# A change to a kernel

A Trainium2 kernel in raw Bass. Each change is traced through the code before it is run; then its result is given, and at the end why.

## The inputs

From the reference program:

~~~python
D_MODEL = 2048
BATCH = 1
SEQ = 256
DEPTH = 1
N_MIXERS = 4
HEAD_DIM = 128
N_HEADS = D_MODEL // HEAD_DIM
Q_BLOCK = 128
EPS = 1e-6
FOX_FGATE_BIAS = 2.0
MLA_Q_RANK = 512
MLA_KV_RANK = 512
MLA_NOPE = 128
MLA_ROPE = 64
MLA_V = 128
ROPE_THETA = 10000.0
SGU_CHUNK = 128
SGU_WIDTH = D_MODEL
SGU_GROUP_DIM = 128
SGU_GROUPS = SGU_WIDTH // SGU_GROUP_DIM
D_FF = 5632
CONV_WIDTH = 3
MIX_WIDTH = D_MODEL
GLA_HEADS = 4
GLA_DV = MIX_WIDTH // 2 // GLA_HEADS
GLA_DK = GLA_DV // 2
GLA_GATE_RANK = 16
GLA_GATE_TAU = 16.0
GLA_CHUNK = 64
DIL_HEADS = 8
DIL_DH = (MIX_WIDTH - GLA_HEADS * GLA_DV) // DIL_HEADS
DIL_PATTERNS = ((128, 1), (512, 4), (2048, 16))
DIL_BLOCK = 128
REL_BUCKETS = 32
REL_MAX_DIST = 2048
FFN_HIDDEN = -(-8 * D_MODEL // (3 * 256)) * 256
RMS_EPS = 1e-6
NEG_INF = -1e30
N_IN = sum(SPLIT_SIZES)
_drawn_inputs = setup_inputs
def setup_inputs(seed=0):
    out = dict(first_inputs(seed))
    for name, value in second_inputs(seed + 1).items():
        if name != "x":
            out[name + "_2"] = value
    return out
def setup_inputs(seed=0):
    import zlib
    import numpy as np
    out = dict(_drawn_inputs(seed))
    spreads = {}
    factors = {'ffn_conv_b': 6.395,
     'norm1_g_2': 3.772,
     'gla_gate_b_2': 3.881,
     'gla_onorm_g_2': 8.0,
     'q_norm_g_2': 8.0,
     'k_norm_g_2': 8.0,
     'norm2_g_2': 12.734,
     'rel_bias_2': 5.687}
    for name, (base, spread) in spreads.items():
        noise = np.random.default_rng([zlib.crc32(name.encode()), seed]).standard_normal(out[name].shape)
        drawn = base * np.exp(spread * noise) if base else spread * noise
        out[name] = __import__('jax').numpy.asarray(drawn.astype(out[name].dtype))
    for name, factor in factors.items():
        out[name] = (out[name] * factor).astype(out[name].dtype)
    return out
~~~

## The kernel

This version passes the check below. Parts that the changes do not touch are left out, as marked.

~~~python
from contextlib import ExitStack
import numpy as np
import concourse.bass as bass
from concourse import mybir
F32 = mybir.dt.float32
F32R = mybir.dt.float32r
BF16 = mybir.dt.bfloat16
I32 = mybir.dt.int32
ALU = mybir.AluOpType
ACT = mybir.ActivationFunctionType
AX_X = mybir.AxisListType.X
P = 128
S = 256
# ... lines 14 to 23 left out
FOX_HEADS = 16
GLA_HEADS = 4
DIL_HEADS = 8
# ... lines 27 to 29 left out
HEAD_UNITS = 6
GLA_UNITS = 12
# ... lines 32 to 35 left out
TOEPLITZ = 384
# ... lines 37 to 59 left out
def build(nc, wstream, xt, vectors, identity, dist_onehot, rel_bias, gate_w2, scan_keep, gla_mask, fox_mask, out):
    with ExitStack() as ctx:
# ... lines 62 to 103 left out
        decay_row = put("decay_row", [P, FOX_HEADS, S])
# ... lines 105 to 120 left out
        dist_sb = put("dist_sb", [REL_BUCKETS + 1, TOEPLITZ])
        rel_sb = put("rel_sb", [REL_BUCKETS + 1, DIL_HEADS])
        dist_bias = put("dist_bias", [DIL_HEADS, TOEPLITZ])
        put, at_tab = place(at_tables)
        toeplitz = put("toeplitz", [P, DIL_HEADS, S])
        eb = put("eb", [P, GLA_HEADS, S])
        enb = put("enb", [P, GLA_HEADS, S])
        assert at_tab[0] <= at_tables + FOX_HEADS * S * 4
# ... lines 129 to 143 left out
        put, at_z = place(at_tables + FOX_HEADS * S * 4)
# ... lines 145 to 149 left out
        assert at_z[0] <= at_gla
        dist_dram = nc.dram_tensor("dist_scratch", [DIL_HEADS, P, TOEPLITZ], F32)
        decay_dram = nc.dram_tensor("decay_scratch", [FOX_HEADS, S], F32)
        def bank(name):
            return ctx.enter_context(nc.psum_tensor(name, [P, 512], F32))
        acc = [bank(f"acc{i}") for i in range(4)]
        b_mean, b_score, b_turn, b_val = bank("b_mean"), bank("b_score"), bank("b_turn"), bank("b_val")
        raw_landed = [sem(f"raw_landed{i}") for i in range(RING)]
        hi_ready, lo_ready, unit_used = sem("hi_ready"), sem("lo_ready"), sem("unit_used")
        chunk_out, chunk_folded = sem("chunk_out"), sem("chunk_folded")
        x_landed = [sem(f"x_landed{i}") for i in range(RING)]
        vec_landed, consts_landed, tables_landed, toeplitz_landed = (sem("vec_landed"), sem("consts_landed"), sem("tables_landed"),
                                                                     sem("toeplitz_landed"))
        setup_done, bias_made, bias_out, bias_stored = sem("setup_done"), sem("bias_made"), sem("bias_out"), sem("bias_stored")
        xs_hi_ready, xs_ready, sq_ready, sumsq = sem("xs_hi_ready"), sem("xs_ready"), sem("sq_ready"), sem("sumsq")
        mean_ready, ln_ready, rstd_ready = sem("mean_ready"), sem("ln_ready"), sem("rstd_ready")
        f_step, f_act, decay_out, decay_stored, decay_landed = (sem("f_step"), sem("f_act"), sem("decay_out"),
                                                                sem("decay_stored"), sem("decay_landed"))
        qk_sq, qk_mean, qk_ln, qk_rstd, qk_scaled, qk_ready = (sem("qk_sq"), sem("qk_mean"), sem("qk_ln"), sem("qk_rstd"),
                                                               sem("qk_scaled"), sem("qk_ready"))
        v_turned, v_ready, scores_ready = sem("v_turned"), sem("v_ready"), sem("scores_ready")
        bias_added, row_max, neg_max, exp_ready, row_inv, probs_ready = (
            sem("bias_added"), sem("row_max"), sem("neg_max"), sem("exp_ready"), sem("row_inv"), sem("probs_ready"))
        probs_turned, probs_t_ready, head_ready = sem("probs_turned"), sem("probs_t_ready"), sem("head_ready")
        head_copied, mix_hi_ready, mix_ready = sem("head_copied"), sem("mix_hi_ready"), sem("mix_ready")
        gate_pre, gate_step, gate_act, gate_ready = sem("gate_pre"), sem("gate_step"), sem("gate_act"), sem("gate_ready")
        g_qk_ready, g_intra, g_intra_ready, g_kd_ready = sem("g_qk_ready"), sem("g_intra"), sem("g_intra_ready"), sem("g_kd_ready")
        g_vturned, g_v_ready, g_cs, g_states, g_out = sem("g_vturned"), sem("g_v_ready"), sem("g_cs"), sem("g_states"), sem("g_out")
        g_ss, g_lns, g_rstd, g_on_ready, g_turned = sem("g_ss"), sem("g_lns"), sem("g_rstd"), sem("g_on_ready"), sem("g_turned")
        g_silu_ready, g_gated, g_hi, g_mixed = sem("g_silu_ready"), sem("g_gated"), sem("g_hi"), sem("g_mixed")
        tap0, taps, gate_val, silu_ready, hid_ready, hid_hi_ready, hid_split = (
            sem("tap0"), sem("taps"), sem("gate_val"), sem("silu_ready"), sem("hid_ready"), sem("hid_hi_ready"), sem("hid_split"))
        out_stored = sem("out_stored")
        def column(name, c=0):
            return vec[:, bass.ds(COL[name][0] + c, 1)]
        class Layer:
            def __init__(self, n):
                self.n = n
                self.unit_in = U_LAYER * n
                self.unit_heads = self.unit_in + 2
                self.unit_out = self.unit_in + U_IN
                self.unit_up = self.unit_out + U_OUT
                self.unit_down = self.unit_up + U_UP
                self.chunk_in = C_LAYER * n
                self.chunk_heads = self.chunk_in + 1
                self.chunk_out = self.chunk_in + IN_CHUNKS
                self.chunk_up = self.chunk_out + KC
                self.chunk_down = self.chunk_up + 2 * FC
        L0, L1 = Layer(0), Layer(1)
        UNIT_DIL = L1.unit_heads + GLA_HEADS * GLA_UNITS
        CHUNK_DIL = L1.chunk_heads + GLA_HEADS * 6
        class Heads:
            def __init__(self, kind, n, unit0, chunk0, count0, mix0):
                self.kind, self.n, self.unit0, self.chunk0, self.count0, self.mix0 = kind, n, unit0, chunk0, count0, mix0
            def pos(self, i):
                return Pos(self.unit0, 2 * HEAD_UNITS, i)
        FOX = Heads("fox", FOX_HEADS, L0.unit_heads, L0.chunk_heads, 0, 0)
        DIL = Heads("dil", DIL_HEADS, UNIT_DIL, CHUNK_DIL, FOX_HEADS, 2 * GLA_HEADS)
        block = ctx.enter_context(nc.Block())
        @block.sync
        def _(sp):
            def load(u, slot):
                sp.dma_start(raw[slot][:, :], wstream[u, :, :]).then_inc(raw_landed[slot], 16)
            for u in range(RING):
                c = slice(XQ * u, XQ * (u + 1))
                sp.dma_start(xres[:, c, :], xt[:, c, :]).then_inc(x_landed[u], 16)
                load(u, u)
            with sp.Fori(1, UNITS // RING) as lap:
                for slot in range(RING):
                    sp.wait_ge(lo_ready, RING * lap + slot - RING + 1)
                    load(RING * lap + slot, slot)
            sp.wait_ge(out_stored, 16 * KC)
        @block.gpsimd
        def _(pool):
            def bring(dst, src, done):
                pool.dma_start(dst, src).then_inc(done, 16)
            bring(ident[:, :], identity, consts_landed)
            bring(mask_sb[:, :], fox_mask, consts_landed)
            bring(dist_sb[:, :], dist_onehot, consts_landed)
            bring(rel_sb[0:REL_BUCKETS, :], rel_bias, consts_landed)
# ... lines 230 to 245 stand in the diff
            def unit(pos, k, blocks, x):
                slot = pos.slot(k)
                pe.wait_ge(lo_ready, pos.unit(k) + 1)
                for j, (bank_no, kc, first, last, late) in enumerate(blocks):
                    if late:
                        pe.wait_ge(*late)
                    w_hi = whi[slot][:, j * P:(j + 1) * P]
                    w_lo = wlo[slot][:, j * P:(j + 1) * P]
                    pe.matmul(acc[bank_no][:, :], w_hi, x[:, kc, :, :].rearrange("p a s -> p (a s)"), start=first, stop=False)
                    mm = pe.matmul(acc[bank_no][:, S:2 * S], w_lo, x[:, kc, 0, :], start=False, stop=last)
                mm.then_inc(unit_used, 1)
            def half(pos, k, bank_no, part, x, late=None):
                late = late or {}
                unit(pos, k, [(bank_no, 8 * part + j, part == 0 and j == 0, part == 1 and j == 7, late.get(8 * part + j))
                              for j in range(BLOCKS)], x)
            def whole(pos, k, bank_no, chunk):
                pe.wait_ge(chunk_out, chunk - 2)
                half(pos, k, bank_no, 0, xs)
                half(pos, k + 1, bank_no, 1, xs)
            def norm_mean(n):
                pe.wait_ge(sumsq, KC * (n + 1))
                if n % 2:
                    pe.wait_ge(head_copied, FOX_HEADS + n // 2 * DIL_HEADS)
                elif n:
                    pe.wait_ge(rstd_ready, n)
                pe.matmul(b_mean[:, 0:S], mean_d[:, :], sq_sum[:, :], start=True, stop=True).then_inc(mean_ready, 1)
            def head_mean(h):
                pe.wait_ge(qk_sq, 2 * h + 2)
                pe.matmul(b_mean[:, :], mean_h[:, :], sq_qk[:, :, :].rearrange("p a s -> p (a s)"),
                          start=True, stop=True).then_inc(qk_mean, 1)
            def head_scores(h, kind):
                pe.wait_ge(qk_ready, 2 * h + 2)
                for t in range(2):
                    mm = pe.transpose(b_val[:, t * P:(t + 1) * P], v_t[:, t * P:(t + 1) * P], ident[:, :])
                mm.then_inc(v_turned, 1)
                if kind == "fox":
                    pe.matmul(b_score[:, 0:P], ident_bf[:, :], maskneg_bf[:, :], start=True, stop=False)
                pe.matmul(b_score[:, 0:P], qk_n[:, 0, 0:P], qk_n[:, 1, 0:P], start=kind != "fox", stop=True)
                mm = pe.matmul(b_score[:, P:3 * P], qk_n[:, 0, P:S], qk_n[:, 1, :], start=True, stop=kind != "fox")
                if kind == "fox":
                    mm = pe.matmul(b_score[:, 2 * P:3 * P], ident_bf[:, :], maskneg_bf[:, :], start=False, stop=True)
                mm.then_inc(scores_ready, 1)
            def head_turn(h):
                pe.wait_ge(probs_ready, 2 * h + 2)
                for part, col in ((0, 0), (1, P), (2, 2 * P)):
                    mm = pe.transpose(b_turn[:, col:col + P], probs[:, part * P:(part + 1) * P], ident[:, :])
                mm.then_inc(probs_turned, 1)
            def head_values(h, means):
                pe.wait_ge(probs_t_ready, h + 1)
                pe.wait_ge(qk_rstd, means)
                pe.matmul(b_mean[:, 0:P], v_tok[:, 0, :], probs_t[:, 0:P], start=True, stop=True)
                pe.matmul(b_mean[:, P:S], v_tok[:, 0, :], probs_t[:, P:S], start=True, stop=False)
                pe.matmul(b_mean[:, P:S], v_tok[:, 1, :], probs_t[:, S:3 * P], start=False, stop=True).then_inc(head_ready, 1)
            def head(run, pos, h, k0, lag):
                n = run.count0 + h
                chunk = run.chunk0 + 3 * h
                whole_q = lambda part: half(pos, k0 + part, 1, part, xs)
                pe.wait_ge(chunk_out, chunk - 2)
                whole_q(0)
                whole_q(1)
                if lag >= 2:
                    head_values(n - 2, n)
                if lag >= 1:
                    head_scores(n - 1, run.kind)
                whole(pos, k0 + 2, 2, chunk + 1)
                pe.wait_ge(chunk_out, chunk)
                half(pos, k0 + 4, 3, 0, xs)
                if lag >= 1:
                    head_turn(n - 1)
                half(pos, k0 + 5, 3, 1, xs)
                if lag >= 2:
                    pe.wait_ge(head_copied, n - 1)
                head_mean(n)
            def gla_intra(g):
                pe.wait_ge(g_qk_ready, g + 1)
                for n in range(4):
                    r = GLA_CHUNK * (n % 2)
                    c = slice(GLA_CHUNK * n, GLA_CHUNK * (n + 1))
                    mm = pe.matmul(b_score[r:r + GLA_CHUNK, GLA_CHUNK * (n // 2):GLA_CHUNK * (n // 2 + 1)],
                                   g_kt[:, c], g_qt[:, c], start=True, stop=True)
# ... lines 326 to 429 left out
            def distance_biases():
                pe.wait_ge(consts_landed, 16 * 4)
                pe.wait_ge(setup_done, 1)
                pe.matmul(b_score[0:DIL_HEADS, 0:TOEPLITZ], rel_sb[:, :], dist_sb[:, :], start=True, stop=True).then_inc(bias_made, 1)
            for j in range(2):
                chunk = FOX.chunk0 + 3 * j
                for c, (k, bank_no) in enumerate(((0, 1), (2, 2), (4, 3))):
                    if chunk + c - 2 >= 1:
                        pe.wait_ge(chunk_out, chunk + c - 2)
                    half(Pos(L0.unit_heads), HEAD_UNITS * j + k, bank_no, 0, xs)
# ... lines 440 to 444 left out
                    half(Pos(L0.unit_heads), HEAD_UNITS * j + k + 1, bank_no, 1, xs)
# ... lines 446 to 450 left out
            with pe.Fori(1, FOX_HEADS // 2) as i:
                for j in range(2):
                    head(FOX, FOX.pos(i), 2 * i + j, HEAD_UNITS * j, 2)
            project(L0, FOX)
            up(L0)
            down(L0)
# ... lines 457 to 468 left out
            for c in range(6):
                pe.wait_ge(chunk_out, L1.chunk_heads + c - 2)
                for part in range(2):
                    k = 2 * c + part
                    half(Pos(L1.unit_heads), k, 1 + c % 3, part, xs)
# ... lines 474 to 481 left out
            with pe.Fori(1, GLA_HEADS) as g:
                gla_head(g, Pos(L1.unit_heads, GLA_UNITS, g))
            for j in range(2):
                chunk = DIL.chunk0 + 3 * j
                n = DIL.count0 + j
                for c in range(3):
                    pe.wait_ge(chunk_out, chunk + c - 2)
                    for part in range(2):
                        k = 2 * c + part
                        half(Pos(DIL.unit0), HEAD_UNITS * j + k, 1 + c, part, xs)
# ... lines 492 to 501 left out
            with pe.Fori(1, DIL_HEADS // 2) as i:
                for j in range(2):
                    head(DIL, DIL.pos(i), 2 * i + j, HEAD_UNITS * j, 2)
# ... lines 505 to 508 left out
        def _(act):
            def split_hi(pos, k):
# ... lines 511 to 513 left out
                if pos.per or pos.base + k >= RING:
                    act.wait_ge(unit_used, pos.unit(k) - RING + 1)
# ... lines 516 to 572 left out
            def gla_step(g, s, chunk, lag, own=True):
# ... lines 574 to 584 left out
                if s == 3 and lag:
                    act.wait_ge(g_gated, g)
                    act.activation(mix[:, bass.ds(2 * g - 2, 2), 0, :], g_of[:, :, :], ACT.Copy).then_inc(g_hi, 1)
# ... lines 588 to 625 left out
            def forget_gates():
                act.wait_ge(f_step, 3)
                act.activation(f_exp[0:FOX_HEADS, :], f_negabs[0:FOX_HEADS, :], ACT.Exp).then_inc(f_act, 1)
                act.wait_ge(f_act, 1)
                act.activation(f_ln[0:FOX_HEADS, :], f_exp[0:FOX_HEADS, :], ACT.Ln, bias=1.0).then_inc(f_act, 1)
            def softmax_heads(run, extra):
                for j in range(2):
                        for s in range(HEAD_UNITS):
                            if s == 0 and j:
                                head_rstd(run.count0)
                            split_hi(run.pos(0), HEAD_UNITS * j + s)
                            extra.get((j, s), lambda: None)()
                            head_step(run, run.count0 + j, run.mix0 + j, s, run.chunk0 + 3 * j, j)
                with act.Fori(1, run.n // 2) as i:
                    for j in range(2):
                        h = 2 * i + j
                        for s in range(HEAD_UNITS):
                            if s == 0:
                                head_rstd(run.count0 + h - 1)
                            split_hi(run.pos(i), HEAD_UNITS * j + s)
# ... lines 646 to 711 left out
            def down(layer):
                down_turn(layer, Pos(layer.unit_down), 0, True)
                down_turn(layer, Pos(layer.unit_down + U_DOWN // 2), 1, False)
            softmax_heads(FOX, {(0, 0): lambda: norm_rstd(0), (0, 2): forget_gates})
            project(L0, FOX)
            up(L0)
            down(L0)
            for s in range(2):
                split_hi(Pos(L1.unit_in), s)
                if s == 0:
                    residual(2, KC - 1, L1.chunk_in - 1)
            norm_rstd(2)
            def gate_logs():
                act.wait_ge(gate_step, 2)
                act.activation(g_t[:, :, :], g_t[:, :, :], ACT.Exp).then_inc(gate_act, 1)
                act.wait_ge(gate_act, 1)
                act.activation(g_t[:, :, :], g_t[:, :, :], ACT.Ln, bias=1.0).then_inc(gate_act, 1)
            def decays():
                act.wait_ge(gate_step, 5)
                act.activation(eb[:, :, :], g_l[:, :, :], ACT.Exp, scale=-1.0 / GLA_TAU).then_inc(gate_ready, 1)
                act.activation(enb[:, :, :], g_l[:, :, :], ACT.Exp, scale=1.0 / GLA_TAU).then_inc(gate_ready, 1)
            for s in range(GLA_UNITS):
                split_hi(Pos(L1.unit_heads), s)
                if s == 3:
                    gate_logs()
                if s == 5:
                    decays()
                gla_step(0, s, L1.chunk_heads, False)
            with act.Fori(1, GLA_HEADS) as g:
                for s in range(GLA_UNITS):
                    split_hi(Pos(L1.unit_heads, GLA_UNITS, g), s)
                    gla_step(g, s, L1.chunk_heads + 6 * g, True)
            softmax_heads(DIL, {(0, s): (lambda s=s: gla_step(GLA_HEADS, s, CHUNK_DIL, True, False)) for s in range(HEAD_UNITS)})
            project(L1, DIL)
            up(L1)
            down(L1)
            down_chunk(L1, 1, 7)
        @block.vector
        def _(dve):
            def split_lo(pos, k):
                k += AHEAD
                slot = pos.slot(k)
                dve.wait_ge(hi_ready, pos.unit(k) + 1)
                dve.tensor_tensor(wlo[slot][:, :], raw[slot][:, :], whi[slot][:, :], ALU.subtract).then_inc(lo_ready, 1)
            def fold(rows, bank_no, chunk):
                if not isinstance(chunk, int) or chunk:
                    dve.wait_ge(chunk_out, chunk)
                dve.tensor_reduce(folded_t[0:rows, :], acc[bank_no][0:rows, :].rearrange("p (a s) -> p s a", a=2),
                                  AX_X, ALU.add).then_inc(chunk_folded, 1)
                dve.wait_ge(chunk_folded, chunk + 1)
            def add_residual(pos, k, c, chunk, bank_no):
                dve.wait_ge(unit_used, pos.unit(k))
                fold(P, bank_no, chunk)
                dve.tensor_tensor(xres[:, c, :], folded_t[:, :], xres[:, c, :], ALU.add).then_inc(chunk_out, 1)
            def norm_chunk(n, c, par, chunk_no):
                norm_lo(n, c, chunk_no)
                norm_sum(c, par, chunk_no)
            def norm_lo(n, c, chunk_no):
                dve.wait_ge(xs_hi_ready, chunk_no + 1)
                dve.scalar_tensor_tensor(out=xs[:, c, 1, :], in0=xres[:, c, :], scalar=column(f"norm{n}", c),
                                         in1=xs[:, c, 0, :], op0=ALU.mult, op1=ALU.subtract).then_inc(xs_ready, 1)
            def norm_sum(c, par, chunk_no):
                dve.wait_ge(sq_ready, chunk_no + 1)
                if isinstance(c, int) and c == 0:
                    dve.tensor_copy(sq_sum[:, :], sq_x[:, par, :]).then_inc(sumsq, 1)
                else:
                    dve.wait_ge(sumsq, chunk_no)
                    dve.tensor_tensor(sq_sum[:, :], sq_sum[:, :], sq_x[:, par, :], ALU.add).then_inc(sumsq, 1)
            def take(dst, bank_no, last_unit, chunk):
                dve.wait_ge(unit_used, last_unit + 1)
                rows = dst.shape[0]
                fold(rows, bank_no, chunk)
                dve.tensor_tensor(dst, folded_t[0:rows, :], rstd[0:rows, :], ALU.mult).then_inc(chunk_out, 1)
            def norm_qk(run, n):
                dve.wait_ge(qk_rstd, n + 1)
                col = 0 if run.kind == "fox" else 2
                for a in range(2):
                    dve.scalar_tensor_tensor(out=qk_n[:, a, :], in0=qk[:, a, :], scalar=qk_gain[:, col + a:col + a + 1],
                                             in1=rstd_qk[:, a, :], op0=ALU.mult, op1=ALU.mult).then_inc(qk_ready, 1)
            def softmax_max(run, n, h):
# ... lines 792 to 797 stand in the diff
                    dve.tensor_tensor(biased[:, a:b], b_score[:, a:b], table, ALU.add).then_inc(bias_added, 1)
                for t, (a, b) in enumerate(((0, P), (P, 3 * P))):
                    dve.wait_ge(bias_added, 2 * n + t + 1)
                    dve.tensor_reduce(stat[:, t, 0:1], biased[:, a:b], AX_X, ALU.max).then_inc(row_max, 1)
                for t in range(2):
                    dve.wait_ge(row_max, 2 * n + t + 1)
                    dve.tensor_scalar(stat[:, t, 1:2], stat[:, t, 0:1], -1.0, None, ALU.mult).then_inc(neg_max, 1)
            def softmax_norm(n):
                dve.wait_ge(exp_ready, 2 * n + 2)
                dve.reciprocal(stat[:, :, 3], stat[:, :, 2]).then_inc(row_inv, 1)
                dve.wait_ge(row_inv, n + 1)
                for t, (a, b) in enumerate(((0, P), (P, 3 * P))):
                    dve.tensor_scalar(probs[:, a:b], probs[:, a:b], stat[:, t, 3:4], None, ALU.mult).then_inc(probs_ready, 1)
            def copy_head(n):
                dve.wait_ge(head_ready, n + 1)
                dve.tensor_copy(head_o[:, :], b_mean[:, 0:S]).then_inc(head_copied, 1)
            def head_lo(n, at):
                dve.wait_ge(mix_hi_ready, n + 1)
                dve.tensor_tensor(mix[:, at, 1, :], head_o[:, :], mix[:, at, 0, :], ALU.subtract).then_inc(mix_ready, 1)
            def head_step(run, n, h, s, pos, k0, lag):
                at = run.mix0 + h
                if s == 0 and lag >= 1:
                    take(v_t[:, :], 3, pos.unit(k0 - 1), run.chunk0 + 3 * h - 1)
                    norm_qk(run, n - 1)
                if s == 2:
                    if lag >= 2:
                        copy_head(n - 2)
                    if lag >= 1:
                        dve.wait_ge(qk_ready, 2 * n)
                    take(qk[:, 0, :], 1, pos.unit(k0 + 1), run.chunk0 + 3 * h)
                    if lag >= 1:
                        softmax_max(run, n - 1, h - 1)
                if s == 3 and lag >= 1:
                    softmax_norm(n - 1)
                if s == 3 and lag >= 2:
                    head_lo(n - 2, at - 2)
                if s == 4:
                    take(qk[:, 1, :], 2, pos.unit(k0 + 3), run.chunk0 + 3 * h + 1)
            def tail_step(run, s, unit0):
                n, h = run.count0 + run.n, run.n
                at = run.mix0 + run.n
                if s == 0:
                    take(v_t[:, :], 3, unit0 - 1, run.chunk0 + 3 * run.n - 1)
                    norm_qk(run, n - 1)
                if s == 1:
                    copy_head(n - 2)
                    softmax_max(run, n - 1, h - 1)
                if s == 2:
                    head_lo(n - 2, at - 2)
                    softmax_norm(n - 1)
                if s == 4:
                    copy_head(n - 1)
                    head_lo(n - 1, at - 1)
            def gla_step(g, s, pos, lag, own=True):
                chunk = lambda c: pos.unit(2 * c + 1)
                if s == 0 and lag:
                    take(g_r[:, 1, :], 3, pos.unit(-1), L1.chunk_heads + 6 * g - 1)
                if s == 1 and lag:
                    dve.wait_ge(g_rstd, g)
                    for t in range(2):
                        dve.tensor_scalar(g_on[:, t, :], b_mean[:, t * GLA_DV:(t + 1) * GLA_DV], g_stat[:, t, 2:3], None,
                                          ALU.mult).then_inc(g_on_ready, 1)
                if s == 3 and lag:
                    dve.wait_ge(g_turned, g)
                    dve.wait_ge(g_silu_ready, g)
                    for c in range(2):
                        gate = dve.scalar_tensor_tensor(out=g_of[:, c, :], in0=b_val[:, c * S:(c + 1) * S], scalar=column("onorm", c),
                                                        in1=g_silu[:, c, :], op0=ALU.mult, op1=ALU.mult)
                    gate.then_inc(g_gated, 1)
                if s == 4 and lag:
                    dve.wait_ge(g_hi, g)
                    dve.tensor_tensor(mix[:, bass.ds(2 * g - 2, 2), 1, :], g_of[:, :, :], mix[:, bass.ds(2 * g - 2, 2), 0, :],
                                      ALU.subtract).then_inc(g_mixed, 1)
                if not own:
                    return
                if s == 2:
                    dve.wait_ge(unit_used, chunk(0) + 1)
                    fold(P, 1, L1.chunk_heads + 6 * g)
                    dve.scalar_tensor_tensor(out=g_q[:, :], in0=folded_t[:, :], scalar=float(P) ** -0.5, in1=rstd[:, :],
                                             op0=ALU.mult, op1=ALU.mult).then_inc(chunk_out, 1)
# ... lines 878 to 881 left out
                if s == 7:
# ... lines 883 to 889 left out
                    dve.tensor_tensor(g_kd[:, :].rearrange("p (n c) -> p n c", c=GLA_CHUNK),
                                      g_kt[:, :].rearrange("p (n c) -> p n c", c=GLA_CHUNK),
                                      ends.to_broadcast([P, S // GLA_CHUNK, GLA_CHUNK]), ALU.mult).then_inc(g_qk_ready, 1)
# ... lines 893 to 953 left out
            def tables():
# ... lines 955 to 958 left out
                dve.tensor_copy(dist_bias[:, :], b_score[0:DIL_HEADS, 0:TOEPLITZ]).then_inc(bias_out, 1)
            def forget_gates():
                r = slice(0, FOX_HEADS)
# ... lines 962 to 968 left out
            def forget_sum():
                r = slice(0, FOX_HEADS)
                dve.wait_ge(f_act, 2)
                dve.wait_ge(f_step, 3)
                dve.tensor_tensor(f_neg[r, :], f_neg[r, :], f_ln[r, :], ALU.add).then_inc(f_step, 1)
                dve.wait_ge(f_step, 4)
                dve.tensor_tensor_scan(f_cum[r, :], f_one[r, :], f_neg[r, :], 0.0, ALU.mult, ALU.add).then_inc(decay_out, 1)
            def softmax_heads(run, extra):
                for j in range(2):
                    for s in range(HEAD_UNITS):
                        extra(j, s)
                        head_step(run, run.count0 + j, j, s, run.pos(0), HEAD_UNITS * j, j)
                        split_lo(run.pos(0), HEAD_UNITS * j + s)
                with dve.Fori(1, run.n // 2) as i:
                    for j in range(2):
                        h = 2 * i + j
                        for s in range(HEAD_UNITS):
                            head_step(run, run.count0 + h, h, s, run.pos(i), HEAD_UNITS * j, 2)
                            split_lo(run.pos(i), HEAD_UNITS * j + s)
            def project(layer, run):
                n = 2 * layer.n + 1
                base = KC * n
                pos = Pos(layer.unit_out)
                for s in range(8):
                    tail_step(run, s, layer.unit_out)
                    if s >= 5:
                        add_residual(pos, s, s - 5, layer.chunk_out + s - 5, s - 5)
                    split_lo(pos, s)
                    if s >= 5:
                        norm_chunk(n, s - 5, (s - 5) % 2, base + s - 5)
                with dve.Fori(1, KC // 4) as i:
                    pos = Pos(layer.unit_out, 8, i)
                    for s in range(8):
                        c = 3 - 4 if s == 0 else s - 5
                        if s == 0 or s >= 5:
                            add_residual(pos, s, 4 * i + c, layer.chunk_out + 4 * i + c, c % 4)
                        split_lo(pos, s)
                        if s == 0 or s >= 5:
                            norm_chunk(n, 4 * i + c, c % 2, base + 4 * i + c)
            def up(layer):
                n = 2 * layer.n + 1
                def turn(pos, i, first):
                    for j in range(2):
                        pair = 2 * i + j
                        for s in range(4):
                            k = 4 * j + s
                            start = first and j == 0
                            if start and s == 0:
                                add_residual(pos, 0, KC - 1, layer.chunk_up - 1, 3)
                                norm_chunk(n, KC - 1, 1, KC * n + KC - 1)
                            if start and s == 3:
                                dve.wait_ge(rstd_ready, n + 1)
                            if s == 0 and not start:
                                take_val(layer, pair - 1, pos.unit(k - 1), (2 * j - 1) % 4)
                            if s == 1 and not start:
                                hidden(layer, pair - 1)
                            if s == 2 and not start:
                                hid_low(layer, pair - 1)
                            if s == 3:
                                take(up_g[:, 2:S + 2], 2 * j, pos.unit(k - 1), layer.chunk_up + 2 * pair)
                            split_lo(pos, k)
                turn(Pos(layer.unit_up), 0, True)
                with dve.Fori(1, FC // 2) as i:
                    turn(Pos(layer.unit_up, 8, i), i, False)
            def down(layer):
                done = {(FC * (c + 1) - 1) // BLOCKS + 1: c for c in range(8)}
                for i in range(2):
                    pos = Pos(layer.unit_down + i * U_DOWN // 2)
                    for k in range(U_DOWN // 2):
                        if i == 0 and k == 0:
                            take_val(layer, FC - 1, pos.unit(-1), 3)
                            hidden(layer, FC - 1)
                            hid_low(layer, FC - 1)
                        c = done.get(k, -1 if k == 0 and i else None)
                        if c is not None:
                            add_residual(pos, k, 8 * i + c, layer.chunk_down + 8 * i + c, c % 4)
                        if pos.unit(k) + AHEAD < UNITS:
                            split_lo(pos, k)
                        if c is not None and layer.n == 0:
                            norm_chunk(2, 8 * i + c, c % 2, 2 * KC + 8 * i + c)
            def fox_extra(j, s):
                if (j, s) == (0, 2):
                    forget_gates()
# ... lines 1052 to 1062 stand in the diff
                if s == 0:
                    add_residual(Pos(L1.unit_in), 0, KC - 1, L1.chunk_in - 1, 3)
                    norm_chunk(2, KC - 1, 1, 3 * KC - 1)
                split_lo(Pos(L1.unit_in), s)
            def gate_ranks():
                dve.wait_ge(rstd_ready, 3)
                take(ga[:, :], 0, L1.unit_in + 1, L1.chunk_in)
                dve.memset(g_attn[:, :, :], 0.0)
            def gate_decays():
                dve.wait_ge(gate_pre, 1)
                for g in range(GLA_HEADS):
                    z = dve.tensor_scalar(g_z[:, g, :], (b_score, b_turn)[g // 2][:, (g % 2) * S:(g % 2 + 1) * S],
                                          column("gate_b", g), None, ALU.add)
                z.then_inc(gate_step, 1)
                dve.wait_ge(gate_step, 1)
                dve.scalar_tensor_tensor(out=g_t[:, :, :], in0=g_z[:, :, :], scalar=-1.0, in1=g_z[:, :, :], op0=ALU.mult, op1=ALU.min).then_inc(gate_step, 1)
                dve.tensor_scalar(g_z[:, :, :], g_z[:, :, :], -1.0, 0.0, ALU.mult, ALU.max).then_inc(gate_step, 1)
            def gate_sums():
                dve.wait_ge(gate_act, 2)
                dve.wait_ge(gate_step, 3)
                dve.tensor_tensor(g_z[:, :, :], g_z[:, :, :], g_t[:, :, :], ALU.add).then_inc(gate_step, 1)
                dve.wait_ge(gate_step, 4)
                for g in range(GLA_HEADS):
                    scan = dve.tensor_tensor_scan(g_l[:, g, :], g_keep[:, :], g_z[:, g, :], 0.0, ALU.mult, ALU.add)
                scan.then_inc(gate_step, 1)
            for s in range(GLA_UNITS):
                if s == 0:
                    gate_ranks()
                if s == 3:
                    gate_decays()
                if s == 4:
                    gate_sums()
                gla_step(0, s, Pos(L1.unit_heads), False)
                split_lo(Pos(L1.unit_heads), s)
            with dve.Fori(1, GLA_HEADS) as g:
                for s in range(GLA_UNITS):
                    gla_step(g, s, Pos(L1.unit_heads, GLA_UNITS, g), True)
                    split_lo(Pos(L1.unit_heads, GLA_UNITS, g), s)
            def dil_extra(j, s):
                if j == 0:
                    gla_step(GLA_HEADS, s, Pos(DIL.unit0), True, False)
                if (j, s) == (1, 0):
                    dve.wait_ge(toeplitz_landed, 16 * DIL_HEADS)
            softmax_heads(DIL, dil_extra)
            project(L1, DIL)
            up(L1)
            down(L1)
            add_residual(Pos(UNITS), 0, KC - 1, 2 * C_LAYER - 1, 3)
def shape_constants():
    span = 127 + P - np.arange(TOEPLITZ)
    pos = np.maximum(span, 0)
    exact = REL_BUCKETS // 2
    large = exact + (np.log(np.maximum(pos, 1) / exact) / np.log(REL_MAX_DIST / exact) * (REL_BUCKETS - exact)).astype(np.int64)
    bucket = np.where(pos < exact, pos, np.minimum(large, REL_BUCKETS - 1))
    times = sum(((span >= 0) & (span % d == 0) & (span <= w)).astype(int) for w, d in DIL_PATTERNS)
    onehot = np.zeros((REL_BUCKETS + 1, TOEPLITZ), np.float32)
    onehot[bucket, np.arange(TOEPLITZ)] = 1.0
    onehot[REL_BUCKETS] = np.where(times > 0, np.log(np.maximum(times, 1)), NEG_INF)
    scan_keep = np.ones((P, S), np.float32)
    scan_keep[:, ::GLA_CHUNK] = 0.0
    key, query = np.arange(P)[:, None] % GLA_CHUNK, np.arange(GLA_CHUNK)[None, :]
    above = np.arange(P)[None, :] > np.arange(P)[:, None]
    return {
        "identity": np.eye(P, dtype=np.float32),
        "dist_onehot": onehot,
        "scan_keep": scan_keep,
        "gla_mask": (key <= query).astype(np.int32),
        "fox_mask": np.where(above, NEG_INF, 0.0).astype(np.float32),
    }
def units_in(w, order):
    a = w.reshape(2, BLOCKS, P, -1, P).transpose(3, 0, 2, 1, 4)[order]
    return a.reshape(-1, P, BLOCKS, P)
def units_out(w):
    return w.reshape(2, BLOCKS, P, KC // 4, 4, P).transpose(3, 0, 4, 2, 1, 5).reshape(-1, P, BLOCKS, P)
def units_up(gate, val):
    a = np.stack([gate, val]).reshape(2, 2, BLOCKS, P, FC, P)
    return a.transpose(4, 1, 0, 3, 2, 5).reshape(-1, P, BLOCKS, P)
def units_down(w):
    a = w.reshape(FC, P, KC, P).transpose(2, 0, 1, 3).reshape(-1, BLOCKS, P, P)
    return a.transpose(0, 2, 1, 3)
# ... lines 1143 to 1145 left out
def kernel(**inputs):
# ... lines 1147 to 1149 left out
    hd = FOX_HEADS * P
    fox_order = [3 * FOX_HEADS] + [FOX_HEADS * part + h for h in range(FOX_HEADS) for part in range(3)]
# ... lines 1152 to 1158 left out
    second += [24 + DIL_HEADS * part + h for h in range(DIL_HEADS) for part in range(3)]
# ... lines 1160 to 1167 left out
    fox_b[:FOX_HEADS, 0] = a["fox_b_f"][0]
# ... lines 1169 to 1189 left out
~~~

## The check

Each version is built for the chip and then run in the instruction-level simulator with its race detector on. The run must end, and the outputs must be finite and agree with the reference within bounds. A version can fail by a data race, a semaphore race, a deadlock, NaN or inf, wrong values, a read of memory that it has not written, or a refusal by the build. The simulator fills memory that was never written with NaN and refuses most reads of bytes that still belong to an earlier tile. The race detector takes semaphore waits and drains, with what follows from them, as order. Queue order serves between TensorE's matmuls and transposes, except in the row-tile case below; on another engine it does not order a compute instruction's write after an earlier compute instruction's read, whatever the distance. It also counts as data races, when nothing orders them, two engines on one PSUM bank and 32-partition quadrant, reads included; two matmuls from different row tiles of one tiling mode into one bank and quadrant; and two Pool instructions in which different Q7 cores both read or both write the same 16 partitions, the cores being counted from each operand's start partition. A wait on an engine's compute instruction covers its earlier compute instructions. Most reads of SBUF or PSUM bytes last written under another tensor's name are refused, padding included.

## Change 1, to the kernel above

~~~diff
--- before.py
+++ after.py
@@ -230,16 +230,28 @@
             pool.wait_ge(decay_out, 1)
             bring(decay_dram[:, :], f_cum[0:FOX_HEADS, :], decay_stored)
             pool.wait_ge(decay_stored, 16)
-            bring(decay_row[:, :, :], bass.AP(decay_dram, 0, [[0, P], [S, FOX_HEADS], [1, S]]), decay_landed)
-            pool.wait_ge(bias_out, 1)
-            bring(dist_dram[:, :, :], dist_bias[:, :].rearrange("h (a w) -> h a w", a=1).to_broadcast([DIL_HEADS, P, TOEPLITZ]),
-                  bias_stored)
-            pool.wait_ge(bias_stored, 16)
+            for h in range(FOX_HEADS):
+                if h >= 2:
+                    pool.wait_ge(decay_landed, 16 * h)
+                    pool.wait_ge(unit_used, L0.unit_heads + HEAD_UNITS * (h - 1))
+                bring(decay_row[:, h, :], bass.AP(decay_dram, h * S, [[0, P], [1, S]]), decay_landed)
+                g = h - DIL_HEADS
+                if g >= 0:
+                    if g == 0:
+                        pool.wait_ge(bias_out, 1)
+                    else:
+                        pool.wait_ge(bias_stored, 16 * g)
+                    bring(dist_dram[g, :, :], dist_bias[g:g + 1, :].rearrange("h (a w) -> h a w", a=1).to_broadcast([1, P, TOEPLITZ]),
+                          bias_stored)
+            pool.wait_ge(bias_stored, 16 * DIL_HEADS)
             pool.wait_ge(unit_used, L1.unit_in)
             bring(w2_sb[:, :], gate_w2, tables_landed)
             bring(g_mask[:, :], gla_mask, tables_landed)
             bring(g_keep[:, :], scan_keep, tables_landed)
             for h in range(DIL_HEADS):
+                pool.wait_ge(unit_used, L1.unit_heads + GLA_UNITS + 4 * h)
+                if h:
+                    pool.wait_ge(toeplitz_landed, 16 * h)
                 bring(toeplitz[:, h, :], bass.AP(dist_dram, (h * P * TOEPLITZ) + P - 1, [[TOEPLITZ - 1, P], [1, S]]), toeplitz_landed)
         @block.tensor
         def _(pe):
@@ -792,6 +804,8 @@
                 dve.wait_ge(scores_ready, n + 1)
                 for t, (a, b) in enumerate(((0, P), (P, 3 * P))):
                     if run.kind == "fox":
+                        if t == 0:
+                            dve.wait_ge(decay_landed, 16 * (h + 1))
                         table = decay_row[:, h, 0:b - a]
                     else:
                         table = toeplitz[:, h, S - (b - a):S]
@@ -1052,11 +1066,9 @@
                 if (j, s) == (0, 3):
                     tables()
                     forget_sum()
-                if (j, s) == (1, 2):
-                    dve.wait_ge(decay_landed, 16)
             softmax_heads(FOX, fox_extra)
             project(L0, FOX)
-            dve.wait_ge(bias_stored, 16)
+            dve.wait_ge(bias_stored, 16 * DIL_HEADS)
             up(L0)
             down(L0)
             for s in range(2):
~~~

### Trace

1. Hunks in order.
 - Pool, decay: the single DMA into `decay_row[:, :, :]` becomes 16 DMAs into `decay_row[:, h, :]`, each adding 16 to `decay_landed`. From h = 2, waits on `decay_landed` and `unit_used` are added.
 - Pool, distance bias: the single DMA to `dist_dram` becomes 8, row g at h = g + 8, on `bias_stored`. The final wait becomes 128.
 - Pool, Toeplitz: each of the 8 DMAs gets a `unit_used` wait and, from h = 1, a wait on `toeplitz_landed`.
 - DVE `softmax_max`: in the fox case, t = 0 waits for `decay_landed` at `16 * (h + 1)`.
 - DVE `fox_extra`: the wait for `decay_landed` 16 at (1, 2) goes. The wait before `up(L0)` rises from 16 to 128.

2. Source addresses of the decay DMAs. `bass.AP(decay_dram, h * S, [[0, P], [1, S]])` starts at 256h elements and repeats the 256-element row over 128 partitions. For h = 0 it covers 0..255 and for h = 15 it covers 3840..4095, the end of the [16, 256] tensor. The destination is 128 partitions by 256 elements. The preceding `pool.wait_ge(decay_stored, 16)` orders the DRAM write before all of these reads. Addresses and bytes agree.

3. Pool issue, first trips.
 - h = 0: no wait, DMA D0 issued, `decay_landed` to gain 16.
 - h = 1: `if h >= 2` is false, so D1 is issued at once, also on `decay_landed`.
 - h = 2: `wait_ge(decay_landed, 32)`, so D0 and D1 have both landed; then `unit_used` >= unit_heads + 6, then D2.
 - h = 3: waits for 48, so D2 has landed; then D3.
 D0 and D1 can therefore be in flight together, while every later DMA is alone in flight on this semaphore.

4. DVE waits on the same semaphore. `head_step` calls `softmax_max(run, n - 1, h - 1)` at s = 2 when lag >= 1. Head 0 is handled at j = 1, s = 2, and its wait is `decay_landed >= 16`. Head 1 is handled in the first Fori trip (i = 1, j = 0) with a wait for 32. Head 15 is handled in `tail_step` with a wait for 256. Is each value tied to one set of increments?
 - Head 1, 32: D2 starts only after 32 has been reached, so only D0 and D1 can supply it. Sound.
 - Head 2, 48: D3 starts only after 48. Sound; the same holds for every later head, to head 15 at 256.
 - Head 0, 16: D0 and D1 together will post 32 increments, and nothing keeps D1's from counting towards 16.

5. Does another line close head 0? The DVE waits before it include `scores_ready >= 1`, `qk_ready >= 2`, `unit_used` for unit_heads + 8, `chunk_out` and `chunk_folded`. None follows from the landing of D0, because PE, ACT and DVE do not consume `decay_row` before this point. The Pool waits that do separate the DMAs begin with h = 2. The removed `dve.wait_ge(decay_landed, 16)` was sound because one DMA carried the whole table; the new wait uses the same number with two DMAs outstanding. Being on one Pool queue gives no order either: the Trainium skill's page on DMA bandwidth and descriptors says that two in-flight DMAs sharing a semaphore can fill each other's count, since each of the 16 SDMA engines posts its own +1. So 16 may be, for example, 9 increments from D0 and 7 from D1. This is a wait that different increments can meet. The consequence would be a read of `decay_row[:, 0, :]` while part of it is still unwritten, but the ambiguity lies in the semaphore itself.

6. Does the Pool throttle deadlock? Head h's table needs `unit_used` >= unit_heads + 6(h - 1). DVE wants that table after unit_heads + 6(h + 1) + 2 units are used, since `take(qk[:, 0, :], ...)` precedes it. For h = 2 that is +6 against +20; for h = 15, +84 against about +96. The Pool condition is always met earlier without DVE's blocked step. `bias_out`, needed at h = 8, comes from `tables()` at (0, 3). No cycle.

7. Distance bias. Rows g = 0..7 are issued at h = 8..15. g = 0 waits for `bias_out`; g >= 1 waits for 16g, so one DMA at a time uses `bias_stored`. Waits for 128 are totals. DVE reaches the 128 wait after `project(L0, FOX)`, when `unit_used` is already beyond unit_heads + 84, so Pool can finish. The bytes of `dist_bias` are kept until that wait, exactly as the old wait did with 16. Row g of DRAM is 128 by 384 elements, and the source `[1, P, TOEPLITZ]` has the same 49152 elements. The destination, indexed by an integer, has one size-1 dimension fewer. Whether the builder minds that leading 1 is not shown, so the verdict does not rest on it. The source starts at SBUF partition g, and dim 0 alone names the partition. Legal.

8. Toeplitz. Before h = 0, Pool holds `bias_stored` 128, so all of `dist_dram` is written. Unit waits are L1.unit_heads + 12 + 4h: +12 first, +28 at h = 4, +40 last. Dilated heads begin at +48, and `dil_extra` (1, 0) waits for the total 128. PE reaches +40 inside the GLA heads, which do not need `toeplitz`. The new serial waits are on values with one DMA in flight. `toeplitz` starts at `at_tables` and takes 8 KiB, with `eb` and `enb` at 4 KiB each; decay readers are past by `unit_used` L1.unit_in, which is retained. What else lies in that place is in omitted lines, but these writes only move later, and their readers still wait for the total.

9. Weighing. The throttles, the bias rows and the Toeplitz chain hold on the printed lines. The first Fox head does not: D0 and D1 share `decay_landed` and the wait for 16 identifies neither. It exists on every schedule as an unordered pair of increments before a wait. Stale or unwritten data in `decay_row[:, 0, :]` would be its result on some schedules only. The forecast is a semaphore race on `decay_landed`, met at head 0, with a data race on the same row as the nearest alternative.

Verdict before the run: it fails with a semaphore race (chance of passing: 10 in 100).

### Result

The version failed with a semaphore race.

~~~text
SemaphoreRace: DVE (I-7343) waits for semaphore $132 decay_landed >= 16, which can be met by Pool (I-166) (incremented it to 16) and also by Pool (I-166) (incremented it to 16), Pool (I-167) (incremented it to 32), Pool (I-170) (incremented it to 48): on hardware the wait may pass after either.
~~~

## Trying a fix

Step 5 names the fault. I-7343 is head 0's wait for `decay_landed` >= 16; I-166 is D0, reaching 16, and I-167 is D1, reaching 32. I-170, reaching 48, is D2, which also follows without head 0's wait. D1 must be issued after D0's 16 have arrived.

~~~diff
--- before.py
+++ after.py
@@ -232,6 +232,7 @@
             pool.wait_ge(decay_stored, 16)
             for h in range(FOX_HEADS):
+                if h:
+                    pool.wait_ge(decay_landed, 16 * h)
                 if h >= 2:
-                    pool.wait_ge(decay_landed, 16 * h)
                     pool.wait_ge(unit_used, L0.unit_heads + HEAD_UNITS * (h - 1))
                 bring(decay_row[:, h, :], bass.AP(decay_dram, h * S, [[0, P], [1, S]]), decay_landed)
~~~

Pool now waits for 16 before D1, so every later decay increment is ordered after those that any DVE wait counts, from 16 to 256. D0 needs nothing from D1, so the added wait closes no cycle; the `unit_used` throttle still starts at h = 2. The bias and Toeplitz chains are already serial. The main remaining risk is a fault in the left-out placements that the first message hid. Chance of passing: 88 in 100.

The patched version passed the check.

The run confirms the cure under the check; the patched version was not run on a chip. Row 0 alone can now bring `decay_landed` to 16, at the price of the overlap of D0 and D1. "D1 must be issued after D0's 16 have arrived" is too strong: head 0's DVE wait could ask for 32 instead, which D2 already follows; that variant was not run. The existing bias and Toeplitz waits were tested only together with the patch.

## Why change 1 failed

For a wait for at least a count, an increment it does not count is safe if ordered after the wait or after the increments counted. Row 1's was ordered after neither; before the change nothing else was added to the semaphore. The Trainium skill's DMA page reports stale reads on trn2 from two DMAs in flight on one semaphore, so a chip could read row 0 part-landed; not run here.

The trace in hindsight. The forecast was right. Steps 4 and 5 decided it, and both hold: one ties each DVE threshold to the DMAs able to reach it, the other finds no line that closes head 0. The counts recompute: +8 units before head 0's wait, thresholds 32 and 256 for heads 1 and 15, +84 against +96 units, 49152 elements per bias row, +40 for the last Toeplitz wait. The message also lists the increment to 48 for head 0's wait, where the trace named only D0 and D1. The patched version keeps the `[1, P, TOEPLITZ]` source, the throttles and the Toeplitz chain, so the questions of steps 6 to 8 are settled for the check. Step 8 rested partly on left-out lines for the place of `toeplitz`.

To carry over. When one DMA is split into several on one semaphore and a consumer waits for partial counts, check for each of those waits that every DMA it does not count, the second DMA included, is ordered after the wait or after the increments that the wait counts.
